# A change to a kernel

A Trainium2 kernel in Tile. Each change is traced through the code before it is run; then its result is given, and at the end why.

## The inputs

From the reference program:

~~~python
D_MODEL = 1024
BATCH = 1
SEQ = 512
DEPTH = 2
N_ATTN_HEADS = 8
HEAD_DIM = D_MODEL // 16
ATTN_DIM = N_ATTN_HEADS * HEAD_DIM
Q_BLOCK = 128
FORGET_BIAS_MEAN = 3.0
POOL_WINDOWS = (2, 4, 8, 16)
N_POOL_GROUPS = len(POOL_WINDOWS)
POOL_GROUP_DIM = D_MODEL // 8
POOL_DIM = N_POOL_GROUPS * POOL_GROUP_DIM
EVEN_IN_DIM = 3 * ATTN_DIM + N_ATTN_HEADS + POOL_DIM
EVEN_MIX_DIM = ATTN_DIM + POOL_DIM
CONV_DIM = D_MODEL
CONV_WIDTH = 31
D_FF = 2816
FFN_CONV_WIDTH = 3
EPS = 1e-6
N_EVEN = (DEPTH + 1) // 2
N_ODD = DEPTH // 2
kernel_name = "fox_pool_conformer_convffn_hybrid"
_drawn_inputs = setup_inputs
def setup_inputs(seed: int = 0) -> dict:
    key = jax.random.key(seed)
    ks = jax.random.split(key, 24)
    nrm = lambda k, shape, s: jax.random.normal(k, shape, jnp.float32) * s
    d = D_MODEL
    return {
        "x": nrm(ks[0], (BATCH, SEQ, d), 1.0),
        "even_norm_g": 1.0 + nrm(ks[1], (N_EVEN, d), 0.05),
        "even_w_in": nrm(ks[2], (N_EVEN, d, EVEN_IN_DIM), d ** -0.5),
        "even_b_f": FORGET_BIAS_MEAN + nrm(ks[3], (N_EVEN, N_ATTN_HEADS), 0.5),
        "even_q_norm_g": 1.0 + nrm(ks[4], (N_EVEN, HEAD_DIM), 0.05),
        "even_k_norm_g": 1.0 + nrm(ks[5], (N_EVEN, HEAD_DIM), 0.05),
        "even_w_pool": nrm(ks[6], (N_EVEN, N_POOL_GROUPS, POOL_GROUP_DIM, POOL_GROUP_DIM), POOL_GROUP_DIM ** -0.5),
        "even_pool_scale": 1.0 + nrm(ks[7], (N_EVEN, POOL_DIM), 0.1),
        "even_w_out": nrm(ks[8], (N_EVEN, EVEN_MIX_DIM, d), EVEN_MIX_DIM ** -0.5),
        "odd_norm_g": 1.0 + nrm(ks[9], (N_ODD, d), 0.05),
        "odd_w_pw1": nrm(ks[10], (N_ODD, d, 2 * CONV_DIM), d ** -0.5),
        "odd_dw_w": nrm(ks[11], (N_ODD, CONV_WIDTH, CONV_DIM), CONV_WIDTH ** -0.5),
        "odd_dw_b": nrm(ks[12], (N_ODD, CONV_DIM), 0.02),
        "odd_ln_g": 1.0 + nrm(ks[13], (N_ODD, CONV_DIM), 0.05),
        "odd_ln_b": nrm(ks[14], (N_ODD, CONV_DIM), 0.02),
        "odd_w_pw2": nrm(ks[15], (N_ODD, CONV_DIM, d), CONV_DIM ** -0.5),
        "ffn_norm_g": 1.0 + nrm(ks[16], (DEPTH, d), 0.05),
        "ffn_w_up": nrm(ks[17], (DEPTH, d, 2 * D_FF), d ** -0.5),
        "ffn_conv_w": nrm(ks[18], (DEPTH, FFN_CONV_WIDTH, 2 * D_FF), FFN_CONV_WIDTH ** -0.5),
        "ffn_conv_b": nrm(ks[19], (DEPTH, 2 * D_FF), 0.02),
        "ffn_w_down": nrm(ks[20], (DEPTH, D_FF, d), D_FF ** -0.5),
    }
def setup_inputs(seed=0):
    import zlib
    import numpy as np
    out = dict(_drawn_inputs(seed))
    spreads = {}
    factors = {'even_q_norm_g': 6.48,
     'even_k_norm_g': 5.615,
     'odd_dw_b': 3.219,
     'odd_ln_b': 6.405,
     'ffn_conv_b': 3.261}
    for name, (base, spread) in spreads.items():
        noise = np.random.default_rng([zlib.crc32(name.encode()), seed]).standard_normal(out[name].shape)
        drawn = base * np.exp(spread * noise) if base else spread * noise
        out[name] = __import__('jax').numpy.asarray(drawn.astype(out[name].dtype))
    for name, factor in factors.items():
        out[name] = (out[name] * factor).astype(out[name].dtype)
    return out
~~~

## The kernel

This version passes the check below.

~~~python
import itertools
import math
from contextlib import ExitStack
import concourse.bass as bass
import concourse.tile as tile
from concourse import mybir
from concourse._compat import with_exitstack
from concourse.masks import make_identity
F32 = mybir.dt.float32
F32R = mybir.dt.float32r
AF = mybir.ActivationFunctionType
ALU = mybir.AluOpType
AX = mybir.AxisListType
P = 128
T = 512
D = 1024
KT = D // P
H = 8
HD = 64
TC = T // 32
NPAIR = H // 2
QB = T // P
DFF = 2816
FT = DFF // P
CW = 31
ENGINES = {"pe": mybir.EngineType.PE, "v": mybir.EngineType.DVE, "s": mybir.EngineType.Activation,
           "g": mybir.EngineType.Pool, "sp": mybir.EngineType.SP}
WINDOWS = (2, 4, 8, 16)
PAD = 16
EPS = 1e-6
MASKED = -1e30
_COLS = (
    ("even_g", KT), ("q_g", 1), ("k_g", 1), ("b_f", 1), ("head", H), ("rows", 6),
    ("inv_pos", PAD), ("pool_scale", 4), ("odd_g", KT), ("ffn_g", 2 * KT), ("dw_b", KT), ("ln_g", KT), ("ln_b", KT), ("dw_w", KT * CW),
    ("cv_w", 2 * 2 * FT * 3), ("cv_b", 2 * 2 * FT),
)
COL, _n = {}, 0
for _name, _w in _COLS:
    COL[_name] = _n
    _n += _w
NCOL = _n
FIRST = COL["odd_g"]
class Plan:
    def __init__(self, free, slots):
        self.free, self.tasks = dict(free), []
        self.slots = {k: [min(free.values())] * n for k, n in slots.items()}
    def add(self, engine, cost, key, fn, *after, lag=0.0, take=(), give=()):
        self.tasks.append((engine, cost, key, fn, after, lag, take, give))
        return len(self.tasks) - 1
    def issue(self):
        n = len(self.tasks)
        into, left, then = [min(self.free.values())] * n, [0] * n, [[] for _ in range(n)]
        for t, task in enumerate(self.tasks):
            for d in task[4]:
                left[t] += 1
                then[d].append(t)
        ready = [t for t in range(n) if left[t] == 0]
        while ready:
            can = []
            for t in ready:
                engine, _, key, _, _, _, take, _ = self.tasks[t]
                if all(self.slots[k] for k in take):
                    at = [into[t]] + [min(self.slots[k]) for k in take]
                    can.append((key, max(at + [self.free.get(engine, at[0])]), t))
            first = min(at for _, at, _ in can)
            _, at, t = min(c for c in can if c[1] <= first + 0.15)
            engine, cost, _, fn, _, lag, take, give = self.tasks[t]
            for k in take:
                self.slots[k].remove(min(self.slots[k]))
            for k in give:
                self.slots[k].append(at + cost)
            self.free[engine] = at + cost
            ready.remove(t)
            for d in then[t]:
                left[d] -= 1
                into[d] = max(into[d], at + cost + lag)
                if left[d] == 0:
                    ready.append(d)
            if fn is not None:
                fn()
@with_exitstack
def hybrid_trunk(ctx: ExitStack, tc: tile.TileContext, x, prm, w_qk, w_v, w_f, w_u, w_pool,
                 w_out, w_pw1, w_dw, w_pw2, w_up, w_down, out):
    nc = tc.nc
    V, S, G, PE = nc.vector, nc.scalar, nc.gpsimd, nc.tensor
    cst = ctx.enter_context(tc.tile_pool(name="cst", bufs=1))
    per = ctx.enter_context(tc.tile_pool(name="per", bufs=1))
    wp = ctx.enter_context(tc.tile_pool(name="wp", bufs=3))
    ps = ctx.enter_context(tc.tile_pool(name="ps", bufs=1, space=bass.MemoryType.PSUM))
    BANKS = {"ps": 3, "s": 4, "o": 1}
    def bank(tag="ps"):
        return ps.tile([P, T], F32, tag=tag, name="bank", bufs=BANKS[tag])
    turn = itertools.cycle(["ps", "s", "ps", "s", "ps", "s", "s", "o"])
    pt = cst.tile([P, NCOL], F32, name="pt")
    res = {"x": per.tile([P, KT, T], F32, tag="x", name="xr")}
    def col(name, i=0, n=1):
        c = COL[name] + i
        return pt[:, c:c + n]
    ones_m = cst.tile([P, P], F32, name="ones_m")
    V.memset(ones_m, 1.0 / D)
    eps = cst.tile([P, 1], F32, name="eps")
    V.memset(eps, EPS)
    warm = cst.tile([P, 1], F32, name="warm")
    S.activation(out=warm, in_=eps, func=AF.Copy)
    ident = cst.tile([P, P], F32, name="ident")
    make_identity(nc, ident)
    def load_raw(src, shape):
        raw = wp.tile([P, *shape], F32, tag="wr", name="raw", bufs=3)
        nc.sync.dma_start(out=raw, in_=src)
        return raw
    def w_high(raw, shape):
        wh = wp.tile([P, *shape], F32R, tag="wh", name="wh", bufs=3)
        S.activation(out=wh, in_=raw, func=AF.Copy)
        return wh
    def w_low(raw, wh, shape, on=V):
        wl = wp.tile([P, *shape], F32R, tag="wl", name="wl", bufs=3)
        on.tensor_tensor(out=wl, in0=raw, in1=wh.bitcast(F32), op=ALU.subtract)
        return wl
    def load_parts(raw, shape, on=V):
        wh = w_high(raw, shape)
        return wh, w_low(raw, wh, shape, on)
    def load(src, shape, on=V):
        return load_parts(load_raw(src, shape), shape, on)
    def products(acc, terms, first=True, last=True):
        n = len(terms)
        for i, (ah, al, bh, bl) in enumerate(terms):
            PE.matmul(acc, lhsT=ah, rhs=bh, start=(first and i == 0), stop=False)
            PE.matmul(acc, lhsT=ah, rhs=bl, start=False, stop=False)
            PE.matmul(acc, lhsT=al, rhs=bh, start=False, stop=(last and i == n - 1))
    def split(src, h, l, g=None):
        if g is None:
            S.activation(out=h, in_=src, func=AF.Copy)
            V.tensor_tensor(out=l, in0=src, in1=h.bitcast(F32), op=ALU.subtract)
        else:
            S.activation(out=h, in_=src, func=AF.Identity, scale=g)
            V.scalar_tensor_tensor(out=l, in0=src, scalar=g, in1=h.bitcast(F32),
                                   op0=ALU.mult, op1=ALU.subtract)
    def fold(src, pool):
        t = pool.tile([P, TC, 32], F32, tag="tt", name="fold")
        V.transpose(out=t.rearrange("p a b -> p (a b)"), in_=src)
        return t[:, :, 0:1]
    def unfold(dst, src):
        V.transpose(out=dst.rearrange("p (a b) -> p a b", b=32), in_=src.to_broadcast([P, TC, 32]))
    def inv_sqrt(src, pool, n=TC):
        r = pool.tile([P, 2 * TC, 1], F32, tag="r16", name="r16", bufs=2)[:, 0:n]
        S.activation(out=r, in_=src, func=AF.Sqrt, bias=eps)
        V.reciprocal(out=r, in_=r)
        return r
    class Normed:
        def __init__(self, gname, goff, tmp):
            self.g, self.goff, self.tmp = gname, goff, tmp
            self.h = per.tile([P, KT, T], F32R, tag="xh", name="xh")
            self.l = per.tile([P, KT, T], F32R, tag="xl", name="xl")
            self.s = per.tile([P, T], F32, tag="ssum", name="ssum")
            self.r = per.tile([P, T], F32, tag="rstd", name="rstd")
        def add(self, k):
            split(res["x"][:, k], self.h[:, k], self.l[:, k], col(self.g, self.goff + k))
            if k == 0:
                S.activation(out=self.s, in_=res["x"][:, k], func=AF.Square)
            else:
                sq = self.tmp.tile([P, T], F32, tag="tt", name="sq")
                S.activation(out=sq, in_=res["x"][:, k], func=AF.Square)
                V.tensor_tensor(out=self.s, in0=self.s, in1=sq, op=ALU.add)
        def finish(self):
            ms = bank("o")
            PE.matmul(ms, lhsT=ones_m, rhs=self.s, start=True, stop=True)
            m16 = fold(ms, self.tmp)
            r16 = inv_sqrt(m16, self.tmp)
            unfold(self.r, r16)
            return m16, r16
    def residual(acc, n, nxt):
        xn = res["x"][:, n]
        V.tensor_tensor(out=xn, in0=acc, in1=xn, op=ALU.add)
        if nxt is None:
            nc.sync.dma_start(out=out[:, n], in_=xn)
        else:
            nxt.add(n)
    own = [slice(0, HD), slice(HD, P)]
    def even_layer(next_norm):
        with tc.tile_pool(name="att", bufs=1) as at, tc.tile_pool(name="att2", bufs=2) as a2, \
                tc.tile_pool(name="att4", bufs=4) as a4:
            idle = bank("o")
            for _ in range(11):
                PE.matmul(idle[:, 0:P], lhsT=ones_m, rhs=ones_m, start=True, stop=True)
            nc.sync.dma_start(out=pt[:, :FIRST], in_=prm[:, :FIRST])
            first_w = (w_f, w_qk[4], w_qk[0])
            raws = [wp.tile([P, KT, P], F32, tag="wr", name="raw", bufs=3) for _ in first_w]
            parts = [(wp.tile([P, KT, P], F32R, tag="wh", name="wh", bufs=3),
                      wp.tile([P, KT, P], F32R, tag="wl", name="wl", bufs=3)) for _ in first_w]
            K2 = KT // 2
            nrm = Normed("even_g", 0, a4)
            accs0 = [bank() for _ in first_w]
            nc.sync.dma_start(out=res["x"][:, 0], in_=x[:, 0])
            for k0 in (0, K2):
                half = slice(k0, k0 + K2)
                for raw, w in zip(raws, first_w):
                    nc.sync.dma_start(out=raw[:, half], in_=w[:, half])
                for k in range(k0 + 1, min(k0 + K2 + 1, KT)):
                    nc.sync.dma_start(out=res["x"][:, k], in_=x[:, k])
            nc.sync.dma_start(out=pt[:, FIRST:], in_=prm[:, FIRST:])
            for k in range(KT):
                nrm.add(k)
                if k % K2 == 0:
                    half = slice(k, k + K2)
                    for raw, (wh, wl) in zip(raws, parts):
                        S.activation(out=wh[:, half], in_=raw[:, half], func=AF.Copy)
                        V.tensor_tensor(out=wl[:, half], in0=raw[:, half],
                                        in1=wh[:, half].bitcast(F32), op=ALU.subtract)
                for acc, (wh, wl) in zip(accs0, parts):
                    products(acc, [(wh[:, k], wl[:, k], nrm.h[:, k], nrm.l[:, k])],
                             first=(k == 0), last=(k == KT - 1))
            def steps(acc, wh, wl):
                for k in range(KT):
                    products(acc, [(wh[:, k], wl[:, k], nrm.h[:, k], nrm.l[:, k])],
                             first=(k == 0), last=(k == KT - 1))
                    yield
            def project(wh, wl):
                acc = bank()
                for _ in steps(acc, wh, wl):
                    pass
                return acc
            m16, r16 = nrm.finish()
            eps_x = at.tile([P, TC, 1], F32, name="eps_x")
            V.tensor_scalar(out=eps_x, in0=m16, scalar1=EPS, scalar2=EPS * EPS - EPS,
                            op0=ALU.mult, op1=ALU.add)
            rtok = at.tile([P, QB, 1], F32, name="rtok")
            for i in range(4):
                rows = slice(32 * i, 32 * i + 32)
                V.tensor_copy(out=rtok[rows], in_=r16[rows].rearrange(
                    "p (t i) o -> p t i o", i=4)[:, :, i])
            at.tile([P, 40], F32, name="gap0")
            ones_h = at.tile([P, P], F32, name="ones_h")
            V.memset(ones_h, 0.0)
            V.memset(ones_h[0:HD, 0:HD], 1.0 / HD)
            V.memset(ones_h[HD:P, HD:P], 1.0 / HD)
            qg8 = at.tile([P, 1], F32, name="qg8")
            V.tensor_scalar(out=qg8, in0=col("q_g"), scalar1=1.0 / math.sqrt(HD), scalar2=None,
                            op0=ALU.mult)
            at.tile([P, 56], F32, name="gap1")
            ident_r = at.tile([P, P], F32R, name="ident_r")
            V.tensor_copy(out=ident_r, in_=ident)
            msk = at.tile([P, P], F32, name="msk")
            G.memset(msk, 0.0)
            G.affine_select(out=msk, in_=msk, compare_op=ALU.is_ge, fill=MASKED, base=0,
                            pattern=[[-1, P]], channel_multiplier=1)
            msk_r = at.tile([P, P], F32R, name="msk_r")
            V.tensor_copy(out=msk_r, in_=msk)
            oth = [own[1], own[0]]
            qB = [at.tile([P, 2, T], F32R, name=f"qB{i}") for i in range(2)]
            f = at.tile([P, T], F32, tag="k0", name="f")
            V.tensor_tensor(out=f, in0=accs0[0], in1=nrm.r, op=ALU.mult)
            e = at.tile([P, T + 64], F32, tag="u", name="e")[:, 0:T]
            S.activation(out=e, in_=f, func=AF.Abs, bias=col("b_f"))
            S.activation(out=e, in_=e, func=AF.Exp, scale=-1.0)
            S.activation(out=e, in_=e, func=AF.Ln, bias=1.0)
            V.tensor_scalar(out=f, in0=f, scalar1=col("b_f"), scalar2=0.0, op0=ALU.add,
                            op1=ALU.min)
            V.tensor_tensor(out=f, in0=f, in1=e, op=ALU.subtract)
            c = at.tile([P, T], F32, tag="mx", name="c")
            V.memset(e, 1.0)
            V.tensor_tensor_scan(out=c, data0=e, data1=f, initial=0.0, op0=ALU.mult, op1=ALU.add)
            ch = at.tile([P, T], F32R, tag="mxh", name="ch")
            cl = at.tile([P, T], F32R, tag="mxl", name="cl")
            split(c, ch, cl)
            ch, cl = ch.bitcast(F32), cl.bitcast(F32)
            def rows_of(out, i):
                t = a4.tile([P, T], F32, tag="tt", name="rows")
                V.tensor_scalar(out=t, in0=ch, scalar1=col("rows", 3 * i),
                                scalar2=col("rows", 3 * i + 2), op0=ALU.mult, op1=ALU.add)
                V.scalar_tensor_tensor(out=out, in0=cl, scalar=col("rows", 3 * i + 1), in1=t,
                                       op0=ALU.mult, op1=ALU.add)
            rows_q = a4.tile([P, T], F32, tag="tt", name="rows_q")
            rows_of(rows_q, 0)
            for i in range(2):
                for b in range(2):
                    V.tensor_copy(out=qB[i][oth[b], b], in_=rows_q[oth[b]])
            rows_k = at.tile([P, T], F32, tag="k0", name="rows_k")
            rows_of(rows_k, 1)
            vhl = per.tile([P, KT, T], F32R, tag="x", name="vhl")
            vh, vl = vhl[:, 0:QB], vhl[:, QB:]
            def values():
                accs = [bank(t) for t in ("s",) * 4]
                for j in range(KT // 2):
                    wh, wl = load(w_v[:, 2 * j:2 * j + 2], [2, T])
                    for t in range(QB):
                        tk = slice(t * P, (t + 1) * P)
                        products(accs[t], [(nrm.h[:, k, tk], nrm.l[:, k, tk], wh[:, k - 2 * j],
                                            wl[:, k - 2 * j]) for k in (2 * j, 2 * j + 1)],
                                 first=(j == 0), last=(j == KT // 2 - 1))
                for t in range(QB):
                    split(accs[t], vh[:, t], vl[:, t], rtok[:, t])
            mh = at.tile([P, KT, T], F32R, name="mh")
            ml = at.tile([P, KT, T], F32R, name="ml")
            def square(acc):
                sq = a4.tile([P, T], F32, tag="tt", name="sq")
                S.activation(out=sq, in_=acc, func=AF.Square)
                return sq
            def mean_square(sq):
                ms = bank("o")
                PE.matmul(ms, lhsT=ones_h, rhs=sq, start=True, stop=True)
                return fold(ms, a4)
            def qk_finish(pr, acc_k, acc_q, m_k, m_q):
                m = at.tile([P, 4, TC, 1], F32, tag="m", name="m")[:, 0:2]
                V.tensor_tensor(out=m[:, 0], in0=m_k, in1=eps_x, op=ALU.add)
                V.tensor_tensor(out=m[:, 1], in0=m_q, in1=eps_x, op=ALU.add)
                r = inv_sqrt(m.rearrange("p a b o -> p (a b) o"), a4, 2 * TC)
                nrmd = []
                for i, (acc, g) in enumerate(((acc_k, col("k_g")), (acc_q, qg8))):
                    t = a4.tile([P, T], F32, tag="tt", name="fac")
                    unfold(t, r[:, i * TC:(i + 1) * TC])
                    V.scalar_tensor_tensor(out=t, in0=acc, scalar=g, in1=t, op0=ALU.mult,
                                           op1=ALU.mult)
                    nrmd.append(t)
                    yield
                kn, qn = nrmd
                kA = a2.tile([P, 2, T], F32R, tag="kA", name="kA")
                kB = a2.tile([P, 2, T], F32R, tag="kB", name="kB")
                qA = a2.tile([P, 2, T], F32R, tag="qA", name="qA")
                for b in range(2):
                    o, p = own[b], oth[b]
                    S.activation(out=kA[o, b], in_=kn[o], func=AF.Copy)
                    S.activation(out=qA[o, b], in_=qn[o], func=AF.Copy)
                    S.activation(out=qA[p, b], in_=qn[o], func=AF.Copy)
                    V.tensor_tensor(out=kA[p, b], in0=kn[o], in1=kA[o, b].bitcast(F32),
                                    op=ALU.subtract)
                    V.tensor_tensor(out=qB[pr % 2][o, b], in0=qn[o], in1=qA[o, b].bitcast(F32),
                                    op=ALU.subtract)
                    yield
                    G.tensor_copy(out=kB[o, b], in_=kA[o, b].bitcast(F32))
                    V.tensor_scalar(out=kB[p, b], in0=rows_k[p],
                                    scalar1=col("head", 2 * pr + b)[p], scalar2=None,
                                    op0=ALU.mult)
                    yield
                ready[pr] = kA, kB, qA, qB[pr % 2]
            def pool_mix(g, acc):
                w = WINDOWS[g]
                u = at.tile([P, T + 64], F32, tag="u", name="u")[:, 0:PAD + T]
                G.memset(u[:, 0:PAD], 0.0)
                V.tensor_tensor(out=u[:, PAD:], in0=acc, in1=nrm.r, op=ALU.mult)
                yield
                cur, sh = u, 1
                while sh < w:
                    nx = a2.tile([P, PAD + T], F32, tag="us", name="us")
                    if 2 * sh < w:
                        G.memset(nx[:, 0:PAD], 0.0)
                    G.tensor_tensor(out=nx[:, PAD:], in0=cur[:, PAD:],
                                    in1=cur[:, PAD - sh:PAD + T - sh], op=ALU.add)
                    cur, sh = nx, 2 * sh
                    yield
                mx = at.tile([P, T], F32, tag="mx", name="mx")
                V.scalar_tensor_tensor(out=mx, in0=cur[:, PAD:], scalar=1.0 / w, in1=u[:, PAD:],
                                       op0=ALU.mult, op1=ALU.subtract)
                V.tensor_tensor(out=mx[:, 0:w - 1], in0=cur[:, PAD:PAD + w - 1],
                                in1=col("inv_pos", 0, w - 1), op=ALU.mult)
                V.tensor_tensor(out=mx[:, 0:w - 1], in0=mx[:, 0:w - 1],
                                in1=u[:, PAD:PAD + w - 1], op=ALU.subtract)
                yield
                xh = at.tile([P, T], F32R, tag="mxh", name="mxh")
                xl = at.tile([P, T], F32R, tag="mxl", name="mxl")
                split(mx, xh, xl)
                wh, wl = load(w_pool[:, g], [P])
                for _ in range(4):
                    yield
                acc = bank()
                products(acc, [(wh, wl, xh, xl)])
                split(acc, mh[:, NPAIR + g], ml[:, NPAIR + g], col("pool_scale", g))
            def out_step(job, k, first, last):
                acc, wh, wl = job
                products(acc, [(wh[:, k], wl[:, k], mh[:, k], ml[:, k])], first, last)
            ready, started, did = {}, [], []
            EARLY = [(n, k) for k in (4, 5, 0, 1, 6, 2) for n in range(2)]
            EARLY += [(2, k) for k in (4, 5, 6, 0, 1, 2, 7)]
            jobs = [("k", 2), ("q", 2), ("u", 0), ("k", 3), ("q", 3), ("u", 1), ("u", 2),
                    ("u", 3)]
            source = {"k": lambda i: w_qk[4 + i], "q": lambda i: w_qk[i], "u": lambda i: w_u[i]}
            def fill():
                def fetch(n):
                    return load(source[jobs[n][0]](jobs[n][1]), [KT, P], G)
                later = [(1, finish1)]
                acc, sq, ms = {}, {}, {}
                w = fetch(0)
                for n, (kind, i) in enumerate(jobs):
                    nxt_w = fetch(n + 1) if n + 1 < len(jobs) else None
                    acc[kind] = bank()
                    for _ in steps(acc[kind], *w):
                        yield
                        later = [(t - 1, f) for t, f in later
                                 if t > 1 or next(f, later) is not later]
                    w = nxt_w
                    if kind == "u":
                        later.append((1, pool_mix(i, acc["u"])))
                        continue
                    sq[kind] = square(acc[kind])
                    def stats(kind=kind, i=i, got=dict(acc), sq=sq[kind]):
                        ms[kind] = mean_square(sq)
                        yield
                        if kind == "q":
                            yield from qk_finish(i, got["k"], got["q"], ms["k"], ms["q"])
                    later.append((3, stats()))
                for n, k in EARLY:
                    if n == 2 and later:
                        for _, f in later:
                            for _ in f:
                                yield
                        later = []
                    if n == len(started):
                        started.append((bank(), *load(w_out[n], [KT, P], G)))
                        did.append([])
                    out_step(started[n], k, not did[n], False)
                    did[n].append(k)
                    yield
                    later = [(t - 1, f) for t, f in later
                             if t > 1 or next(f, later) is not later]
                for _, f in later:
                    for _ in f:
                        yield
            m_k, m_q = mean_square(square(accs0[1])), mean_square(square(accs0[2]))
            for _ in qk_finish(0, accs0[1], accs0[2], m_k, m_q):
                pass
            values()
            accs1 = [project(*load(source[t](1), [KT, P])) for t in "kq"]
            m_k, m_q = mean_square(square(accs1[0])), mean_square(square(accs1[1]))
            finish1 = qk_finish(1, accs1[0], accs1[1], m_k, m_q)
            def logits(pr, b, qb):
                kA, kB, qA, qb_ = ready[pr]
                n = (qb + 1) * P
                tk = slice(qb * P, n)
                s = bank("s")
                sn = s[:, 0:n]
                PE.matmul(sn, lhsT=qA[:, b, tk], rhs=kA[:, b, 0:n], start=True, stop=False)
                PE.matmul(sn, lhsT=qb_[:, b, tk], rhs=kB[:, b, 0:n], start=False, stop=False)
                PE.matmul(s[:, tk], lhsT=ident_r, rhs=msk_r, start=False, stop=True)
                nm = a4.tile([P, 1], F32, tag="nm", name="nm")
                V.tensor_reduce(out=nm, in_=sn, axis=AX.X, op=ALU.max, negate=True)
                p = a4.tile([P, T], F32, tag="p", name="p", bufs=3)
                z = a4.tile([P, 1], F32, tag="z", name="z")
                S.activation(out=p[:, 0:n], in_=sn, func=AF.Exp, bias=nm, accum_out=z)
                V.reciprocal(out=z, in_=z)
                V.tensor_scalar(out=p[:, 0:n], in0=p[:, 0:n], scalar1=z, scalar2=None,
                                op0=ALU.mult)
                return p
            def turned(p, qb, ph, pl):
                pT = bank("s")
                for j in range(qb + 1):
                    PE.transpose(pT[:, j * P:(j + 1) * P], p[:, j * P:(j + 1) * P], ident)
                at_ = slice(qb, 4 * qb + 1, 3)
                with tc.high_priority():
                    split(pT[:, 0:(qb + 1) * P].rearrange("p (j q) -> p j q", q=P), ph[:, at_],
                          pl[:, at_])
            def weighted(pr, b, ph, pl):
                acc = bank("o")
                vc = slice(pr * P, (pr + 1) * P)
                for j in range(QB):
                    blk = slice(4 * j, 3 * j + QB)
                    products(acc[:, j * P:T], [(vh[:, j, vc], vl[:, j, vc], ph[:, blk], pl[:, blk])],
                             first=(j == 0), last=(j == QB - 1))
                split(acc[own[b]], mh[own[b], pr], ml[own[b], pr])
            PACE = 2.3
            items = [(pr, b, qb) for pr in range(NPAIR) for b in range(2)
                     for qb in reversed(range(QB))]
            fl, done = fill(), 0
            with tc.manual_schedule(engines={mybir.EngineType.PE}):
                pend = [logits(*items[0]), logits(*items[1])]
                after = None
                for i, (pr, b, qb) in enumerate(items):
                    if qb == QB - 1:
                        ph = at.tile([P, 13, P], F32R, tag="ph", name="ph")
                        pl = at.tile([P, 13, P], F32R, tag="pl", name="pl")
                    ahead = items[min(i + 2, len(items) - 1)]
                    while done < PACE * (i + 1) or ahead[0] not in ready:
                        done += 1
                        if next(fl, 0) == 0:
                            break
                    if i + 2 < len(items):
                        pend.append(logits(*ahead))
                    if after is not None:
                        weighted(*after)
                        after = None
                    turned(pend.pop(0), qb, ph, pl)
                    if qb == 0:
                        after = pr, b, ph, pl
                weighted(*after)
                for _ in fl:
                    pass
            res["x"] = per.tile([P, KT, T], F32, tag="x", name="xr")
            for k in range(KT):
                nc.sync.dma_start(out=res["x"][:, k], in_=x[:, k])
            nxt = next_norm()
            for n in range(KT):
                job = started[n] if n < len(started) else (bank(next(turn)),
                                                    *load(w_out[n], [KT, P]))
                done_k = did[n] if n < len(did) else []
                order = [k for k in (4, 5, 6, 0, 1, 2, 7, 3) if k not in done_k]
                for k in order:
                    out_step(job, k, not done_k and k == order[0], k == order[-1])
                residual(job[0], n, nxt)
            nxt.finish()
            return nxt
    FOURS = (0, 2, 1, 5, 3, 4, 5, 5)
    ON_G = (14, 11, 10, 9, 8, 5, 3, 2)
    APART = (0, 1, 2, 4, 5, 6, 7)
    def odd_layer(nrm, next_norm):
        with tc.tile_pool(name="cnv", bufs=1) as cv, tc.tile_pool(name="cnv2", bufs=2) as c2, \
                tc.tile_pool(name="cnv4", bufs=4) as c4, \
                tc.tile_pool(name="cnv6", bufs=6) as c6, \
                tc.tile_pool(name="cnvd", bufs=2, space=bass.MemoryType.DRAM) as dr:
            v = cv.tile([P, KT, T], F32, name="v")
            ones_t = cv.tile([P, P], F32R, name="ones_t")
            w4 = cv.tile([P, KT * 32], F32, name="w4")
            nc.sync.dma_start(out=w4, in_=w_dw)
            eye = cv.tile([P, 2, 32], F32, name="eye")[:, 0:1]
            fourth = [slice(32 * q, 32 * q + 32) for q in range(4)]
            for q in fourth:
                V.tensor_copy(out=eye[q, 0], in_=ident[q, q])
            stack = [cv.tile([P, 4, CW + T], F32, name=f"stack{i}") for i in range(2)]
            for st in stack:
                G.memset(st[:, :, 0:CW], 0.0)
            sv = cv.tile([P, T], F32, name="sv")
            sq = cv.tile([P, T], F32, name="sqs")
            mus = cv.tile([P, T], F32, name="mus")
            rs = cv.tile([P, T], F32, name="rs")
            zh = cv.tile([P, KT, T], F32R, name="zh")
            dg = cv.tile([P, sum(FOURS), 4, 32], F32, tag="zl", name="dg")
            for i in range(KT):
                m0, m1 = sum(FOURS[:i]), sum(FOURS[:i + 1])
                if m0 < m1:
                    n = 4 * FOURS[i]
                    wi = w4[:, 32 * i:32 * i + n].rearrange("p (m o) -> p m o", o=1)
                    G.tensor_tensor(out=dg[:, m0:m1].rearrange("p m g c -> p (m g) c"),
                                    in0=eye.to_broadcast([P, n, 32]),
                                    in1=wi.to_broadcast([P, n, 32]), op=ALU.mult)
            V.memset(rs[:, 0:P], -1.0 / P)
            V.tensor_copy(out=ones_t, in_=rs[:, 0:P])
            v0, v0h, v0l = mus, zh[:, KT - 2], zh[:, KT - 1]
            plan = Plan({"pe": 0.0, "v": -4.0, "s": -4.0, "g": -4.0, "sp": -12.0},
                        {"raw": 3, "wh": 3, "wl": 3, "ps": 3, "s": 4, "o": 1, "a": 2, "tt": 2,
                         "u": 4, "d": 2, "stack0": 1, "stack1": 1, "y2": 2, "tap": 6})
            add = plan.add
            r_known = add(None, 0.0, 0.0, None, lag=5.0)
            squares = {}
            def conv(i, pivot, sums):
                mine = {}
                s0, s1 = 4 * FOURS[i], 4 * FOURS[i] + ON_G[i]
                y = v[:, i]
                def wcol(s):
                    return col("dw_w", i * CW + CW - 1 - s)
                def shifted(s):
                    return mine["u"][:, CW - s:CW - s + T]
                def gemm(j):
                    tag = ("ps", "ps", "ps", "o")[(2 * i + j) % 4]
                    def raw():
                        mine["raw", j] = load_raw(w_pw1[2 * i + j], [KT, P])
                    def high():
                        mine["wh", j] = w_high(mine["raw", j], [KT, P])
                    def low():
                        mine["wl", j] = w_low(mine["raw", j], mine["wh", j], [KT, P])
                    def mm():
                        mine["acc", j] = bank(tag)
                        wh, wl = mine["wh", j], mine["wl", j]
                        products(mine["acc", j], [(wh[:, k], wl[:, k], nrm.h[:, k], nrm.l[:, k])
                                                  for k in range(KT)])
                    key = i + 0.4 * j
                    t = add("sp", 1.4, key - 9.0, raw, lag=2.2, take=["raw"])
                    t = add("s", 0.95, key - 9.0, high, t, take=["wh"])
                    t = add("v", 1.14, key - 9.0, low, t, take=["wl"], give=["raw"])
                    return add("pe", 5.2, key - 6.2, mm, t, take=[tag], give=["wh", "wl"]), tag
                def times_r(j):
                    mine["g", j] = c2.tile([P, T], F32, tag=("a", "tt")[j], name="ab")
                    V.tensor_tensor(out=mine["g", j], in0=mine["acc", j], in1=nrm.r, op=ALU.mult)
                def sigmoid():
                    S.activation(out=mine["g", 1], in_=mine["g", 1], func=AF.Sigmoid)
                def zeros():
                    mine["u"] = c4.tile([P, CW + T], F32, tag="u", name="u")
                    G.memset(mine["u"][:, 0:CW], 0.0)
                def gated():
                    V.tensor_tensor(out=mine["u"][:, CW:], in0=mine["g", 0], in1=mine["g", 1],
                                    op=ALU.mult)
                (t0, tag0), (t1, tag1) = gemm(0), gemm(1)
                key = i - 2.8
                z = add("g", 0.06, key, zeros, take=["u"])
                t0 = add("v", 0.6, key, lambda: times_r(0), t0, r_known, take=["a"], give=[tag0])
                t1 = add("v", 0.6, key, lambda: times_r(1), t1, r_known, take=["tt"], give=[tag1])
                t1 = add("s", 0.55, key, sigmoid, t1)
                u = add("v", 0.6, key, gated, t0, t1, z, give=["a", "tt"])
                def spill():
                    mine["d"] = dr.tile([P, 3 + T], F32, tag="d", name="d")
                    nc.sync.dma_start(out=mine["d"], in_=mine["u"][:, CW - 3:])
                def fetch(n):
                    nc.sync.dma_start(out=stack[i % 2][fourth[n], :, CW:],
                                      in_=mine["d"][:, 3 - n:3 - n + T].rearrange(
                                          "(g c) t -> c g t", c=32))
                def mean(n):
                    if n == 0:
                        mine["c"] = bank("s")
                    PE.matmul(mine["c"], lhsT=ones_t, rhs=(v0h, v0l)[n], start=(n == 0), stop=False)
                def four(m):
                    for g in range(4):
                        PE.matmul(mine["c"][fourth[g]], lhsT=dg[:, sum(FOURS[:i]) + m, g],
                                  rhs=stack[i % 2][:, g, CW - 4 * m:CW - 4 * m + T],
                                  start=False, stop=(m == FOURS[i] - 1))
                used, parts = [], []
                if i > 0:
                    st = f"stack{i % 2}"
                    t = add("sp", 0.8, -9.0, spill, u, lag=2.2, take=["d"])
                    t = add(None, 0.0, 0.0, None, t, take=[st])
                    used = [add("sp", 0.4, -9.0, lambda n=n: fetch(n), t, lag=2.6)
                            for n in range(4)]
                    add(None, 0.0, 0.0, None, *used, give=["d"])
                    t = add("pe", 0.22, i - 2.0, lambda: mean(0), pivot[0], take=["s"])
                    t = add("pe", 0.22, i - 2.0, lambda: mean(1), pivot[1], t)
                    for m in range(FOURS[i]):
                        t = add("pe", 0.94, i - 2.0, lambda m=m: four(m), t, *used,
                                give=[st] * (m == FOURS[i] - 1))
                    parts.append(t)
                def begin_g():
                    mine["y2"] = c2.tile([P, T], F32, tag="y2", name="y2")
                    S.activation(out=mine["y2"], in_=shifted(s0), func=AF.Identity,
                                 scale=wcol(s0), bias=col("dw_b", i))
                def tap_s(s):
                    mine[s] = c6.tile([P, T], F32, tag="tap", name="tap")
                    S.activation(out=mine[s], in_=shifted(s), func=AF.Identity, scale=wcol(s))
                def tap_g(s):
                    G.tensor_tensor(out=mine["y2"], in0=mine["y2"], in1=mine[s], op=ALU.add)
                g = b = add("s", 0.6, i + 2.8, begin_g, u, take=["y2"])
                for s in range(s0 + 1, s1):
                    t = add("s", 0.61, i + 2.8, lambda s=s: tap_s(s), b, take=["tap"])
                    g = add("g", 1.23, i + 2.8, lambda s=s: tap_g(s), g, t, lag=0.1, give=["tap"])
                used.append(g)
                def begin_v(s):
                    mine["e"] = bank("s")
                    V.tensor_scalar(out=mine["e"], in0=shifted(s), scalar1=wcol(s), scalar2=None,
                                    op0=ALU.mult)
                def tap_v(s):
                    acc = mine["e" if i in APART else "c"]
                    V.scalar_tensor_tensor(out=acc, in0=shifted(s), scalar=wcol(s), in1=acc,
                                           op0=ALU.mult, op1=ALU.add)
                for s in range(s1, CW):
                    key = i + 1.3 + (2 * s >= s1 + CW)
                    if s == s1 and i in APART:
                        t = add("v", 0.67, key, lambda s=s: begin_v(s), u, lag=0.13, take=["s"])
                    else:
                        t = add("v", 0.67, key, lambda s=s: tap_v(s), u,
                                parts[0] if s == s1 else t, lag=0.13)
                used.append(t)
                add(None, 0.0, 0.0, None, *used, give=["u"])
                def total(out, acc, y2):
                    V.tensor_tensor(out=out, in0=mine[acc], in1=y2, op=ALU.add)
                def square():
                    squares[i] = c2.tile([P, T], F32, tag="a", name="sq")
                    S.activation(out=squares[i], in_=y, func=AF.Square)
                if i > 0:
                    key = i + 2.4
                    if i in APART:
                        g = add("v", 0.6, key, lambda: total(mine["y2"], "e", mine["y2"]), g, t,
                                give=["s"])
                        parts.append(g)
                    else:
                        parts += [g, t]
                    t = add("v", 0.6, key, lambda: total(y, "c", mine["y2"]), *parts,
                            give=["s", "y2"])
                    q = add("s", 0.55, key, square, t, take=["a"])
                    if i < KT - 1:
                        sums[0] = add("g", 1.23, i + 8.5, lambda: G.tensor_tensor(
                            out=sv, in0=sv, in1=y, op=ALU.add), t, sums[0])
                        sums[1] = add("g", 1.23, i + 8.5, lambda: G.tensor_tensor(
                            out=sq, in0=sq, in1=squares[i], op=ALU.add), q, sums[1], give=["a"])
                    return pivot, sums
                def high():
                    S.activation(out=v0h, in_=v0, func=AF.Copy)
                def low():
                    V.tensor_tensor(out=v0l, in0=v0, in1=v0h.bitcast(F32), op=ALU.subtract)
                def first_mean():
                    mine["c"] = bank("s")
                    PE.matmul(mine["c"], lhsT=ones_t, rhs=v0h, start=True, stop=False)
                    PE.matmul(mine["c"], lhsT=ones_t, rhs=v0l, start=False, stop=True)
                t = add("v", 0.6, -9.0, lambda: total(v0, "e", mine["y2"]), g, t,
                        give=["s", "y2"])
                h = add("s", 0.55, -9.0, high, t)
                l = add("v", 0.6, -9.0, low, h)
                t = add("pe", 0.43, -9.0, first_mean, l, take=["s"])
                t = add("v", 0.6, -9.0, lambda: total(y, "c", v0), t, give=["s"])
                return (h, l), [
                    add("g", 1.83, 5.0, lambda: G.tensor_copy(out=sv, in_=y), t),
                    add("s", 0.55, 1.0, lambda: S.activation(out=sq, in_=y, func=AF.Square), t)]
            pivot, sums = None, None
            for i in range(KT):
                pivot, sums = conv(i, pivot, sums)
            with tc.manual_schedule(engines=set(ENGINES.values())):
                plan.issue()
            S.activation(out=warm, in_=eps, func=AF.Sqrt)
            mu = bank("s")
            PE.matmul(mu, lhsT=ones_m, rhs=sv, start=True, stop=False)
            m2 = bank("o")
            PE.matmul(m2, lhsT=ones_m, rhs=sq, start=True, stop=False)
            PE.matmul(mu, lhsT=ones_m, rhs=v[:, KT - 1], start=False, stop=True)
            PE.matmul(m2, lhsT=ones_m, rhs=squares[KT - 1], start=False, stop=True)
            zl = cv.tile([P, KT, T], F32R, tag="zl", name="zl")
            def less_mean(k):
                V.tensor_tensor(out=v[:, k], in0=v[:, k], in1=mus, op=ALU.subtract)
            def parts_of(k):
                y, g, b = v[:, k], col("ln_g", k), col("ln_b", k)
                V.tensor_tensor(out=y, in0=y, in1=rs, op=ALU.mult)
                S.activation(out=zh[:, k], in_=y, func=AF.Silu, scale=g, bias=b)
                S.activation(out=y, in_=y, func=AF.Silu, scale=g, bias=b)
            def low_part(k):
                V.tensor_tensor(out=zl[:, k], in0=v[:, k], in1=zh[:, k].bitcast(F32),
                                op=ALU.subtract)
            with tc.manual_schedule(engines={ENGINES["v"]}):
                mu16 = fold(mu, c2)
                var = cv.tile([P, TC, 1], F32, name="var")
                V.tensor_tensor(out=var, in0=mu16, in1=mu16, op=ALU.mult)
                unfold(mus, mu16)
                m216 = fold(m2, c2)
                V.tensor_tensor(out=var, in0=m216, in1=var, op=ALU.subtract)
                V.tensor_scalar(out=var, in0=var, scalar1=0.0, scalar2=None, op0=ALU.max)
                less_mean(0)
                r16 = inv_sqrt(var, c2)
                unfold(rs, r16)
                parts_of(0)
                for k in range(1, KT):
                    less_mean(k)
                    parts_of(k)
                    if k > 1:
                        low_part(k - 2)
                low_part(KT - 2)
                low_part(KT - 1)
            nxt = next_norm()
            K2 = KT // 2
            def half(n, k0):
                w = load(w_pw2[n:n + 2, :, k0:k0 + K2].rearrange("n p k c -> p n k c"), [2, K2, P])
                return [[(w[0][:, i, k], w[1][:, i, k], zh[:, k0 + k], zl[:, k0 + k])
                         for k in range(K2)] for i in range(2)]
            terms = half(0, 0) + half(2, 0) + half(4, 0)
            accs = [bank(t) for t in ("ps", "ps", "ps", "s", "s", "s")]
            for k in range(K2):
                for n in range(6):
                    ah, al, bh, _ = terms[n][k]
                    PE.matmul(accs[n], lhsT=ah, rhs=bh, start=(k == 0), stop=False)
                    PE.matmul(accs[n], lhsT=al, rhs=bh, start=False, stop=False)
                for n in range(6):
                    ah, _, _, bl = terms[n][k]
                    PE.matmul(accs[n], lhsT=ah, rhs=bl, start=False, stop=False)
            for n in (0, 2, 4):
                terms = half(n, K2)
                for i in range(2):
                    products(accs[n + i], terms[i], first=False)
                    residual(accs[n + i], n + i, nxt)
            for n in (6, 7):
                wh, wl = load(w_pw2[n], [KT, P])
                acc = bank("ps")
                products(acc, [(wh[:, k], wl[:, k], zh[:, k], zl[:, k]) for k in range(KT)])
                residual(acc, n, nxt)
            nxt.finish()
            return nxt
    def ffn(layer, nrm, next_norm):
        with tc.tile_pool(name="ffn", bufs=1) as fp, tc.tile_pool(name="ffn2", bufs=2) as f2:
            ah = fp.tile([P, FT, T], F32R, name="ah")
            al = fp.tile([P, FT, T], F32R, name="al")
            for i in range(FT):
                ys = []
                for j in range(2):
                    wh, wl = load(w_up[layer, 2 * i + j], [KT, P])
                    acc = bank(next(turn))
                    products(acc, [(wh[:, k], wl[:, k], nrm.h[:, k], nrm.l[:, k])
                                   for k in range(KT)])
                    ct = layer * 2 * FT + j * FT + i
                    u = f2.tile([P, T], F32, tag="tt", name="u")
                    V.tensor_tensor(out=u, in0=acc, in1=nrm.r, op=ALU.mult)
                    y = f2.tile([P, T], F32, tag=f"y{j}", name="y")
                    S.activation(out=y, in_=u, func=AF.Identity, scale=col("cv_w", 3 * ct + 2),
                                 bias=col("cv_b", ct))
                    for s in (1, 2):
                        V.scalar_tensor_tensor(out=y[:, s:], in0=u[:, 0:T - s],
                                               scalar=col("cv_w", 3 * ct + 2 - s), in1=y[:, s:],
                                               op0=ALU.mult, op1=ALU.add)
                    ys.append(y)
                S.activation(out=ys[0], in_=ys[0], func=AF.Silu)
                V.tensor_tensor(out=ys[0], in0=ys[0], in1=ys[1], op=ALU.mult)
                split(ys[0], ah[:, i], al[:, i])
            nxt = next_norm(f2)
            for n in range(KT):
                acc = bank(next(turn))
                for k0 in range(0, FT, KT):
                    kk = min(KT, FT - k0)
                    wh, wl = load(w_down[layer, n][:, k0:k0 + kk], [kk, P])
                    products(acc, [(wh[:, k], wl[:, k], ah[:, k0 + k], al[:, k0 + k])
                                   for k in range(kk)], first=(k0 == 0), last=(k0 + kk == FT))
                residual(acc, n, nxt)
            if nxt is not None:
                nxt.finish()
            return nxt
    tmp = ctx.enter_context(tc.tile_pool(name="tmp", bufs=2))
    n1 = even_layer(lambda: Normed("ffn_g", 0, tmp))
    n2 = ffn(0, n1, lambda fp: Normed("odd_g", 0, tmp))
    n3 = odd_layer(n2, lambda: Normed("ffn_g", KT, tmp))
    ffn(1, n3, lambda fp: None)
def _tiles(w, order=None):
    k, n = w.shape
    t = w.reshape(k // P, P, n // P, P).transpose(2, 1, 0, 3)
    return t if order is None else t[order]
def _columns(v):
    return v.reshape(-1, P).T
def kernel(**inputs):
    import numpy as np
    import concourse.bacc as bacc
    from concourse.bass_utils import run_bass_kernel_spmd
    a = {k: np.asarray(v) for k, v in inputs.items()}
    w_in = a["even_w_in"][0]
    A = H * HD
    q, k, v, f, u = np.split(w_in, [A, 2 * A, 3 * A, 3 * A + H], axis=1)
    w_f = np.zeros((D, P), np.float32)
    b_f = np.zeros((P, 1), np.float32)
    head = np.zeros((P, H), np.float32)
    rows = np.zeros((P, 6), np.float32)
    for p in (0, 8, 16, 24, 64, 72, 80, 88):
        w_f[:, p:p + H] = f
        b_f[p:p + H, 0] = a["even_b_f"][0]
        head[p:p + H] = np.eye(H, dtype=np.float32)
        rows[p:p + H] = ((1, 0, 0, 0, 0, 1), (0, 1, 0, 0, 0, 1), (0, 0, 1, -1, 0, 0),
                         (0, 0, 1, 0, -1, 0))[p % 64 // 8]
    prm = {
        "even_g": _columns(a["even_norm_g"]), "odd_g": _columns(a["odd_norm_g"]),
        "ffn_g": _columns(a["ffn_norm_g"]),
        "q_g": np.concatenate([a["even_q_norm_g"][0]] * 2)[:, None],
        "k_g": np.concatenate([a["even_k_norm_g"][0]] * 2)[:, None],
        "b_f": b_f, "pool_scale": _columns(a["even_pool_scale"]),
        "dw_b": _columns(a["odd_dw_b"]), "ln_g": _columns(a["odd_ln_g"]),
        "ln_b": _columns(a["odd_ln_b"]),
        "dw_w": a["odd_dw_w"][0].reshape(CW, KT, P).transpose(2, 1, 0).reshape(P, -1),
        "cv_w": a["ffn_conv_w"].reshape(2, 3, 2 * FT, P).transpose(3, 0, 2, 1).reshape(P, -1),
        "cv_b": _columns(a["ffn_conv_b"]), "head": head, "rows": rows,
        "inv_pos": np.broadcast_to((1.0 / np.arange(1, PAD + 1)).astype(np.float32), (P, PAD)),
    }
    prm = np.concatenate([prm[n] for n, _ in _COLS], axis=1)
    w_dw = np.zeros((D, 32), np.float32)
    w_dw[:, :CW] = a["odd_dw_w"][0][::-1].T
    w_dw = w_dw.reshape(KT, 4, 32, 8, 4).transpose(4, 2, 0, 3, 1).reshape(P, -1)
    pairs = np.arange(2 * KT).reshape(2, KT).T.reshape(-1)
    fpairs = np.arange(2 * FT).reshape(2, FT).T.reshape(-1)
    arrays = {
        "x": a["x"][0].T.reshape(KT, P, T).transpose(1, 0, 2),
        "prm": prm,
        "w_qk": np.concatenate([_tiles(q), _tiles(k)]),
        "w_v": v.reshape(KT, P, A).transpose(1, 0, 2),
        "w_f": _tiles(w_f)[0],
        "w_u": _tiles(u),
        "w_pool": a["even_w_pool"][0].transpose(1, 0, 2),
        "w_out": _tiles(a["even_w_out"][0]),
        "w_pw1": _tiles(a["odd_w_pw1"][0], pairs),
        "w_dw": w_dw,
        "w_pw2": _tiles(a["odd_w_pw2"][0]),
        "w_up": np.stack([_tiles(w, fpairs) for w in a["ffn_w_up"]]),
        "w_down": np.stack([_tiles(w) for w in a["ffn_w_down"]]),
    }
    nc = bacc.Bacc("TRN2", target_bir_lowering=False, num_devices=1)
    given, args = {}, []
    for name, arr in arrays.items():
        arr = np.ascontiguousarray(arr)
        given[f"in_{name}"] = arr
        args.append(nc.dram_tensor(f"in_{name}", arr.shape, mybir.dt.from_np(arr.dtype),
                                   kind="ExternalInput").ap())
    args.append(nc.dram_tensor("out_0", (P, KT, T), F32, kind="ExternalOutput").ap())
    with tile.TileContext(nc) as tc:
        hybrid_trunk(tc, *args)
    r = run_bass_kernel_spmd(nc, [given], core_ids=[0])
    o = r.results[0]["out_0"]
    return np.ascontiguousarray(o.transpose(1, 0, 2).reshape(D, T).T)[None]
~~~

## The check

Each version is built for the chip and then run in the instruction-level simulator with its race detector on. The run must end, and the outputs must be finite and agree with the reference within bounds. A version can fail by a data race, a semaphore race, a deadlock, NaN or inf, wrong values, a read of memory that it has not written, or a refusal by the build. The simulator fills memory that was never written with NaN and refuses most reads of bytes that still belong to an earlier tile. Tile gives a tile its slot at its first write; tiles of one tag take their slots in the order in which the code first writes them, while other ready work may be reordered; a deadlock over slots is found when the kernel is built.

## Change 1, to the kernel above

~~~diff
--- before.py
+++ after.py
@@ -375,7 +375,7 @@
             source = {"k": lambda i: w_qk[4 + i], "q": lambda i: w_qk[i], "u": lambda i: w_u[i]}
             def fill():
                 def fetch(n):
-                    return load(source[jobs[n][0]](jobs[n][1]), [KT, P], G)
+                    return load(source[jobs[n][0]](jobs[n][1]), [KT, P])
                 later = [(1, finish1)]
                 acc, sq, ms = {}, {}, {}
                 w = fetch(0)
@@ -397,6 +397,7 @@
                         if kind == "q":
                             yield from qk_finish(i, got["k"], got["q"], ms["k"], ms["q"])
                     later.append((3, stats()))
+                w = [load(w_out[0], [KT, P])]
                 for n, k in EARLY:
                     if n == 2 and later:
                         for _, f in later:
@@ -404,8 +405,11 @@
                                 yield
                         later = []
                     if n == len(started):
-                        started.append((bank(), *load(w_out[n], [KT, P], G)))
+                        started.append((bank(), *(w.pop() if n < 2 else load_parts(raw, [KT, P]))))
                         did.append([])
+                        if n == 0:
+                            w.append(load(w_out[1], [KT, P]))
+                            raw = load_raw(w_out[2], [KT, P])
                     out_step(started[n], k, not did[n], False)
                     did[n].append(k)
                     yield
@@ -436,8 +440,7 @@
                 z = a4.tile([P, 1], F32, tag="z", name="z")
                 S.activation(out=p[:, 0:n], in_=sn, func=AF.Exp, bias=nm, accum_out=z)
                 V.reciprocal(out=z, in_=z)
-                V.tensor_scalar(out=p[:, 0:n], in0=p[:, 0:n], scalar1=z, scalar2=None,
-                                op0=ALU.mult)
+                S.activation(out=p[:, 0:n], in_=p[:, 0:n], func=AF.Copy, scale=z)
                 return p
             def turned(p, qb, ph, pl):
                 pT = bank("s")
@@ -482,13 +485,18 @@
                 weighted(*after)
                 for _ in fl:
                     pass
+            raws = [load_raw(w_out[3], [KT, P])]
             res["x"] = per.tile([P, KT, T], F32, tag="x", name="xr")
             for k in range(KT):
                 nc.sync.dma_start(out=res["x"][:, k], in_=x[:, k])
+                if k in (1, 3):
+                    raws.append(load_raw(w_out[len(raws) + 3], [KT, P]))
             nxt = next_norm()
             for n in range(KT):
-                job = started[n] if n < len(started) else (bank(next(turn)),
-                                                    *load(w_out[n], [KT, P]))
+                if n >= len(started):
+                    raw = raws.pop(0) if raws else load_raw(w_out[n], [KT, P])
+                    started.append((bank(next(turn)), *load_parts(raw, [KT, P])))
+                job = started[n]
                 done_k = did[n] if n < len(did) else []
                 order = [k for k in (4, 5, 6, 0, 1, 2, 7, 3) if k not in done_k]
                 for k in order:
~~~

### Trace

1. The diff, hunk by hunk.
- `fetch(n)` drops the argument `G`, so `w_low` runs on `V`. Tags `wr`, `wh`, `wl` (3 slots each) are touched in the same order.
- After the jobs loop comes `w = [load(w_out[0], [KT, P])]`, a first write of one tile in each of `wr`, `wh`, `wl`.
- In the EARLY loop, `started.append` takes `w.pop()` for n < 2 and otherwise `load_parts(raw, ...)`. At n == 0, `w_out[1]` is loaded and the raw of `w_out[2]` is fetched.
- `logits`: the scaling of `p` by `z` moves from `V.tensor_scalar` to `S.activation(..., func=AF.Copy, scale=z)`, in place.
- Tail: `raws` holds raws 3, 4 and 5, interleaved with the `x` DMAs; `started` is extended in the n loop and `job = started[n]`.

2. `fetch` on V. `on.tensor_tensor(out=wl, in0=raw, in1=wh.bitcast(F32), op=ALU.subtract)` has two SBUF inputs, both starting at partition 0, and an F32R output. The default `on=V` already produces such tiles in `values()` through `load(w_v[...])`. The operands are legal and the arithmetic is the same subtraction. Only PE is under `manual_schedule` here, so V is not bound to code order across unrelated work. Closed.

3. Names in `fill`. After n = 7, `w = nxt_w` is None, then `w` becomes a one-element list holding (wh, wl). First EARLY item (0, 4): `n == len(started)` is 0 == 0, so `(bank(), *w.pop())` has three elements. The list is then empty, receives `w_out[1]`, and `raw` is bound. Item (1, 4): 1 == len(started), pop gives `w_out[1]`. Item (2, 4): `load_parts(raw, ...)` uses the raw of `w_out[2]`. `raw` is a local of the generator, bound at n == 0 before the read at n == 2. The conditional evaluates only the chosen branch. Each index matches its weight block.

4. Do the three `wh`/`wl` slots suffice, given that `pool_mix` also loads into these tags inside `later`? Each `pool_mix(g)` advances once per step, since t = 1 leads to a `next` on every tick.
- g = 1 (w = 4): yields are 1 + 2 + 1 + 4 = 8. It loads at its 5th `next` and multiplies at its 9th. It starts on job 6's ticks (8 of them), so it finishes on job 7's first tick.
- g = 2 (w = 8): yields are 1 + 3 + 1 + 4 = 9. It loads at its 6th `next`, inside job 7, and multiplies at its 10th. Eight ticks pass in job 7, so two remain for EARLY.
- g = 3 (w = 16): yields are 1 + 4 + 1 + 4 = 10. It loads at its 7th `next` and multiplies at its 11th. All of these are in EARLY.

5. Order of first writes in `wh` from there: job 7's weights, pool1, pool2, w_out0, w_out1, pool3, w_out2. When w_out0 is written, all job 7 matmuls have been issued, and only pool2 has readers still ahead. When w_out1 is written the live tiles are pool2, w_out0 and w_out1: exactly three, and none of the slots needed waits on a later PE instruction. PE then runs (0,4), tick, (1,4), tick; on the second tick pool2's `products` issues and frees its slot. Pool3's load comes on the 7th tick and takes that slot. EARLY gives 12 steps with n < 2, so 12 ticks, and pool3's 11th `next` falls inside them. The drain before n == 2 covers any rest. Then w_out2 takes pool3's slot. Three is the maximum, and PE order contains no cycle.

6. The `wr` slots: is the held raw of `w_out[2]` a trap? It is read only at n == 2, after pool3's load. Raws before it (pool2, w_out0, w_out1) are consumed by S and V, whose instructions come earlier and wait on no later slot: w_out1's `wh` slot was shown free in step 5. So pool3's raw takes one of their slots while w_out2's raw keeps its own. Closed.

7. PSUM `ps` (3 banks). `bank()` is still evaluated before the weight tuple, at the same point of the generator, and the new loads take no bank. At (0,4), job 7's accumulator and `started[0]` are live. Its `u` read comes on the first tick, then `started[1]` and, at the second tick, pool2's accumulator: three. Pool2's accumulator is read by `split` immediately. Pool3 reuses it, then `started[2]` follows. The count never needs a fourth bank.

8. The `logits` scaling. `z` is written by `accum_out=z` of Exp, then by `V.reciprocal(out=z, in_=z)`, then read by S as the per-partition scale. Does S reading what V just wrote have an order? Tile tracks the write and the read across engines and generates the semaphore. The input and output of the new ACTIVATE are the same `p[:, 0:n]`, element for element, so there is no shifted overlap. The Trainium skill (ScalarE: Activation LUTs) says ACTIVATE computes `func(scale * in + bias)` with scale as an immediate or a [128,1] pointer, and that copy is present in every table set. Whether the builder accepts `Copy` with a tensor scale is not shown by a printed line: existing tensor-scale uses take `Identity`, existing `Copy` uses have no scale. The skill's tables page (ScalarE activation tables) mentions special operand handling for Copy but no ban on the scale. `scale=z` has F32 dtype and [P, 1] shape. Without a bias, the operation is a plain product, the same value up to rounding. This stays a small residual risk.

9. `p` has 3 slots. Its readers are the transposes in `turned`; `pend` holds two and a third is appended before the pop. The live count is at most 3, and the change adds no `p` tile. Moving its last writer from V to S keeps the transpose waiting on that writer.

10. Tail raws. `raws` starts with raw 3. At k = 1, `len(raws) + 3` is 4; at k = 3 it is 5. All three `wr` slots are then held. The previous raws (w_out2 and pool3 included) were consumed inside `fill`, which `for _ in fl: pass` has drained. In code order raw 3 stands before x 0, and raws 4 and 5 stand behind x DMAs that wait for `vhl` (tag `x`). The last readers of `vhl` are the matmuls of the final `weighted`, which need no w_out3 to 5. No cycle.

11. The n loop. For n = 0, 1, 2, `job = started[n]` with len 3. n = 3 pops raw 3, n = 4 raw 4, n = 5 raw 5; n = 6 and 7 find `raws` empty and load `w_out[n]`. Raw 6 takes raw 3's slot, whose S and V reads precede it. `wh` for n = 3 needs w_out0's slot, and all n = 0 `out_step` calls are issued before it. n = 4 takes w_out1's and n = 5 takes w_out2's. `done_k` tests `len(did)`, which remains 3, so n ≥ 3 starts with `first` true at k = 4 and covers all eight k. `next(turn)` is called for n = 3..7, the same five times, so later bank tags do not shift.

12. The rebinding of `raws` in `even_layer` replaces the list of the first three weights, whose last use is the k loop at the top; `fill` reads no outer `raws`. No new tag, pool or shape appears, so SBUF does not grow.

13. Weighing. The tightest place is `wh`/`wl` with w_out1 loaded while pool2's weights are still unread. It closes because `pool_mix(2)` reaches `products(acc, [(wh, wl, xh, xl)])` on the second EARLY tick, before pool3 asks for a slot. The riskiest new access is `S.activation(... func=AF.Copy, scale=z)`. Its data order closes by Tile's dependency on `V.reciprocal(out=z, in_=z)`; builder acceptance is the only remainder. The forecast is that the version passes.

Verdict before the run: it passes the check (chance of passing: 88 in 100).

### Result

The version passed the check. It also gave the right result on a Trainium2 chip.

## Why change 1 passed

A near version deadlocked:

~~~text
DeadlockException: Deadlock detected!
Tile raw_1800 (needed by I-1801, InstDMACopy from kernel.py::109) is waiting for a slot of tag 'wr' of pool 'wp' (bufs=3); all of that tag's slots are held by raw_1717, raw_1791, raw_1796.
Tile wh_1719 (needed by I-1720, InstActivation from kernel.py::113) is waiting for a slot of tag 'wh' (without tag= or offset=, a tile's tag is its name) of pool 'wp' (bufs=3); all of that tag's slots are held by wh_1583, wh_1590, wh_1620.
If the tiles on a line above must be live at the same time, raise bufs= for their tag or give some of them another tag.
  line 869, in kernel: with tile.TileContext(nc) as tc:
~~~

From that version to this one:

~~~diff
--- before.py
+++ after.py
@@ -398,5 +398,5 @@
                             yield from qk_finish(i, got["k"], got["q"], ms["k"], ms["q"])
                     later.append((3, stats()))
-                w = load(w_out[0], [KT, P])
+                w = [load(w_out[0], [KT, P])]
                 for n, k in EARLY:
                     if n == 2 and later:
@@ -406,7 +406,9 @@
                         later = []
                     if n == len(started):
-                        started.append((bank(), *w))
+                        started.append((bank(), *(w.pop() if n < 2 else load_parts(raw, [KT, P]))))
                         did.append([])
-                        w = load(w_out[n + 1], [KT, P]) if n < 2 else None
+                        if n == 0:
+                            w.append(load(w_out[1], [KT, P]))
+                            raw = load_raw(w_out[2], [KT, P])
                     out_step(started[n], k, not did[n], False)
                     did[n].append(k)
~~~

The tightest place is tag `wh` (and `wl`), with three slots. `started[0]` and `started[1]` keep their weights past `fill`: `out_step` reads them for k = 7 and 3 in the last n loop. One slot is left to rotate. It must serve `w_pool` 2, then `w_pool` 3, then `w_out[2]`. `raw = load_raw(w_out[2], [KT, P])` takes only a `wr` slot early. `load_parts(raw, [KT, P])` writes `wh` at n == 2, after `later` is drained, so the `w_pool` 3 product has been issued by then.

The near version ran `w = load(w_out[n + 1], [KT, P]) if n < 2 else None`, so at (1, 4) it wrote the parts of `w_out[2]` before `w_pool` 3 loaded. The message shows `wh_1719` waiting on `wh_1583`, `wh_1590` and `wh_1620`. These are likely the parts of `w_out[0]`, `w_out[1]` and `w_out[2]`, with `wh_1719` that of `w_pool` 3. All three are still to be read at k = 7, where `out_step` needs the part of `mh` that `pool_mix(3)` writes from the `w_pool` 3 product, so these reads follow that product: a cycle. `raw_1717` is then never consumed. Likely it, `w_out[3]` and `w_out[4]` hold `wr` while `raw_1800`, for `w_out[5]`, waits.

The deciding rule, slots given in order of first write, comes from the stated check and is confirmed by the message.

The trace in hindsight. Steps 4 and 5 decided it. Recounted, `pool_mix(2)` has 9 yields and multiplies at its 10th `next`, on the second EARLY tick; `pool_mix(3)` loads at its 7th and multiplies at its 11th, inside the 12 steps with n < 2; `w_out[2]` then takes that slot.

Step 8 has one false statement: "existing tensor-scale uses take `Identity`". `parts_of` also has `func=AF.Silu, scale=g`. The doubt left there, whether `AF.Copy` accepts `scale=z`, is settled for the builder, the simulator and the chip by the result. Steps 6 and 10 hold for `wr`.

To carry over. When a weight load is moved earlier under a fixed PE order, list which tiles of its tag stay live past the loop, and check that the remaining slots serve every load still to come in first-write order. Fetching the raw tile early and splitting it late avoids holding a `wh` slot.
